# A change to a kernel

A Trainium2 kernel in raw Bass. Each change is traced through the code before it is run; then its result is given, and at the end why.

## The inputs

From the reference program:

~~~python
D_MODEL = 1024
BATCH = 1
SEQ = 512
DEPTH = 2
N_MIXERS = 3
D_FF = 2816
LN_EPS = 1e-5
ALPHA = (2 * DEPTH) ** 0.25
BETA = (8 * DEPTH) ** -0.25
GRID_W = 64
NA_HEADS = 16
NA_HEAD_DIM = D_MODEL // NA_HEADS
NA_ROWS = 8
NA_COLS = 16
NA_QB = 16
HGRN_HEAD_DIM = 128
HGRN_HEADS = D_MODEL // HGRN_HEAD_DIM
HGRN_CHUNK = 64
S5_GROUP_CH = 16
S5_STATE = 64
S5_GROUPS = D_MODEL // S5_GROUP_CH
S5_GROUP_BLOCK = 16
N_NA_LAYERS = (DEPTH + N_MIXERS - 1) // N_MIXERS
N_HGRN_LAYERS = (DEPTH + N_MIXERS - 2) // N_MIXERS
N_S5_LAYERS = (DEPTH + N_MIXERS - 3) // N_MIXERS
kernel_name = 'hybrid_na_hgrn2_s5_macaron_deepnorm_encoder'
_drawn_inputs = setup_inputs
def setup_inputs(seed: int = 0) -> dict:
    key = jax.random.key(seed)
    ks = jax.random.split(key, 24)
    d = D_MODEL
    def nrm(k, shape, s):
        return jax.random.normal(k, shape, jnp.float32) * s
    s5_shape = (N_S5_LAYERS, 2, S5_GROUPS, S5_STATE)
    n_idx = jnp.arange(S5_STATE, dtype=jnp.float32)
    return {
        'x': nrm(ks[0], (BATCH, SEQ, d), 1.0),
        'c': nrm(ks[1], (BATCH, d), 1.0),
        'ada_w': nrm(ks[2], (DEPTH, d, 9 * d), d ** -0.5),
        'ada_b': nrm(ks[3], (DEPTH, 9 * d), 0.01),
        'ln_g': 1.0 + nrm(ks[4], (DEPTH, 3, d), 0.01),
        'ln_b': nrm(ks[5], (DEPTH, 3, d), 0.01),
        'ffn_w_in': nrm(ks[6], (DEPTH, 2, d, 2 * D_FF), d ** -0.5),
        'ffn_w_out': nrm(ks[7], (DEPTH, 2, D_FF, d), BETA * D_FF ** -0.5),
        'na_w_qkv': nrm(ks[8], (N_NA_LAYERS, d, 3 * d), d ** -0.5),
        'na_rpb': nrm(ks[9], (N_NA_LAYERS, NA_HEADS, 2 * NA_ROWS - 1, 2 * NA_COLS - 1), 0.1),
        'na_w_out': nrm(ks[10], (N_NA_LAYERS, d, d), BETA * d ** -0.5),
        'hgrn_w_in': nrm(ks[11], (N_HGRN_LAYERS, d, 5 * d), d ** -0.5),
        'hgrn_lb_logits': nrm(ks[12], (2, DEPTH, d), 0.1),
        'hgrn_norm_g': 1.0 + nrm(ks[13], (N_HGRN_LAYERS, d), 0.01),
        'hgrn_w_out': nrm(ks[14], (N_HGRN_LAYERS, d, d), BETA * d ** -0.5),
        's5_a_re': -0.5 + nrm(ks[15], s5_shape, 0.01),
        's5_a_im': math.pi * n_idx + nrm(ks[16], s5_shape, 0.01),
        's5_log_dt': jax.random.uniform(ks[17], (N_S5_LAYERS, 2, S5_GROUPS), jnp.float32, math.log(1e-3), math.log(1e-1)),
        's5_b_re': nrm(ks[18], (N_S5_LAYERS, S5_GROUPS, S5_STATE, S5_GROUP_CH), (2 * S5_GROUP_CH) ** -0.5),
        's5_b_im': nrm(ks[19], (N_S5_LAYERS, S5_GROUPS, S5_STATE, S5_GROUP_CH), (2 * S5_GROUP_CH) ** -0.5),
        's5_c_re': nrm(ks[20], (N_S5_LAYERS, S5_GROUPS, S5_GROUP_CH, S5_STATE), S5_STATE ** -0.5),
        's5_c_im': nrm(ks[21], (N_S5_LAYERS, S5_GROUPS, S5_GROUP_CH, S5_STATE), S5_STATE ** -0.5),
        's5_d': nrm(ks[22], (N_S5_LAYERS, d), 1.0),
        's5_w_out': nrm(ks[23], (N_S5_LAYERS, d, 2 * d), BETA * d ** -0.5),
    }
def setup_inputs(seed=0):
    import zlib
    import numpy as np
    out = dict(_drawn_inputs(seed))
    spreads = {}
    factors = {'ada_b': 7.337, 'na_rpb': 8.0, 'hgrn_lb_logits': 8.0, 'hgrn_norm_g': 8.0}
    for name, (base, spread) in spreads.items():
        noise = np.random.default_rng([zlib.crc32(name.encode()), seed]).standard_normal(out[name].shape)
        drawn = base * np.exp(spread * noise) if base else spread * noise
        out[name] = jnp.asarray(drawn.astype(out[name].dtype))
    for name, factor in factors.items():
        out[name] = (out[name] * factor).astype(out[name].dtype)
    return out
~~~

## The kernel

This version passes the check below. Parts that the changes do not touch are left out, as marked.

~~~python
from contextlib import ExitStack
import concourse.bass as bass
from concourse import mybir
class Phase:
    def __init__(self, kind, iters, body, kt, ffn=None, layer=None, sub=None, half=None, tile0=0, mixer=None, last=False,
                 per_tile=1, ln=None):
        self.kind, self.iters, self.body, self.kt = kind, iters, body, kt
        self.ffn, self.layer, self.sub, self.half, self.tile0 = ffn, layer, sub, half, tile0
        self.mixer, self.last, self.per_tile, self.ln = mixer, last, per_tile, ln
        self.ada = None
class AdaRide:
    def __init__(self, n, ride0, layer, half0, start=0):
        self.n, self.ride0, self.layer, self.half0, self.start = n, ride0, layer, half0, start
P = 128
# ... lines 15 to 21 left out
T = 512
D = 1024
KT = D // P
F = 2816
FT = F // P
LAYERS = 2
MODS = 9
# ... lines 29 to 33 left out
HD = D // NA_HEADS
# ... lines 35 to 37 left out
KEYS = ROWS * KW
KEY_START = [0, 8, 24, 32]
# ... lines 40 to 46 left out
HG_BANK = [0, 1, 2, 0, 1]
MIX_OUT_BANK = [[0, 1, 2, 4], [5, 0, 1, 2]]
CH = 64
NCH = T // CH
HALF_PAIRS = [12, 10]
NLN = 6
PIPELINED = ("na", "hg")
# ... lines 54 to 64 stand in the diff
        self.w_hi_done = sem("w_hi_done")
        self.w_lo_done = sem("w_lo_done")
        self.unit_done = sem("unit_done")
        self.pair_free = sem("pair_free")
        self.silu_done = sem("silu_done")
# ... lines 70 to 89 left out
        self.norm_done = sem("norm_done")
        self.h_hi_done = sem("h_hi_done")
        self.h32_done = sem("h32_done")
        self.h_ready = sem("h_ready")
# ... lines 94 to 97 left out
        self.vec_mm = sem("vec_mm")
# ... lines 99 to 104 left out
        self.xt_done = sem("xt_done")
        self.ada_step = sem("ada_step")
        self.acc_out_ready = sem("acc_out_ready")
        self.ada_reduced = sem("ada_reduced")
# ... lines 109 to 174 left out
        self.boot_loaded = [sem(f"boot_loaded{s}") for s in range(8)]
        self.ada_loaded = [sem(f"ada_loaded{s}") for s in range(4)]
        self.tab_loaded = [sem(f"tab_loaded{s}") for s in range(2)]
def plan_phases():
    phases = []
    def add(**k):
        phases.append(Phase(**k))
    for ffn in range(4):
        layer, sub = ffn // 2, ffn % 2
        for half, pairs in enumerate(HALF_PAIRS):
            add(kind="in", ffn=ffn, layer=layer, sub=sub, half=half, iters=pairs // 2, body=4, kt=KT, tile0=half * HALF_PAIRS[0])
            add(kind="out", ffn=ffn, layer=layer, sub=sub, half=half, iters=KT // 2, body=4, kt=pairs // 2, tile0=half * HALF_PAIRS[0],
                last=half == 1, per_tile=2, ln=[0, 2, 3, 5][ffn])
# ... lines 188 to 195 left out
        phases[n].ada = AdaRide(m, ride - start, layer, half[layer] - start, start)
# ... lines 197 to 217 left out
def build(nc, x_in, c_in, ada_w, ada_b, ln_g, ln_b, ffn_w_in, ffn_w_out, na_w_qkv, na_rpb, na_w_out,
          hgrn_w_in, hgrn_lb_logits, hgrn_norm_g, hgrn_w_out, out):
    phases = plan_phases()
    ctx = ExitStack()
    with ctx:
        def sb(name, shape, dt=F32, where=ctx):
            return where.enter_context(nc.sbuf_tensor(name, shape, dt))
        sb("lead", [P, 96])
        x = sb("x", [P, KT, T])
        h_hi = sb("h_hi", [P, KT, T], F32R)
        h_lo = sb("h_lo", [P, KT, T], F32R)
        raw = [sb(f"raw{s}", [P, KT, P]) for s in range(4)]
        w_hi = [sb(f"w_hi{s}", [P, KT, P], F32R) for s in range(4)]
# ... lines 231 to 237 left out
        h32 = [sb(f"h32_{i}", [P, T]) for i in range(2)]
        ident = sb("ident", [P, P])
        mean_w = sb("mean_w", [P, P])
        head_w = sb("head_w", [P, P])
        one = sb("one", [P, 1])
# ... lines 243 to 245 left out
        c_silu = sb("c_silu", [P, KT])
        mods = sb("mods", [P, LAYERS, MODS, KT])
        A = sb("A", [P, NLN, KT])
        B = sb("B", [P, NLN, KT])
        M = sb("M", [P, NLN, KT])
        AG = sb("AG", [P, NLN, KT])
        AB = sb("AB", [P, NLN, KT])
        lb = sb("lb", [P, 2, KT])
        lb1 = sb("lb1", [P, 2, KT])
        small = sb("small", [P, 4, 2 * KT])
        sb("gap", [P, 112])
# ... lines 257 to 263 stand in the diff
            g_hi = sb("g_hi", [P, HALF_PAIRS[0], T], F32R, where=reg)
            g_lo = sb("g_lo", [P, HALF_PAIRS[0], T], F32R, where=reg)
# ... lines 266 to 273 stand in the diff
            ona_lo = sb("ona_lo", [P, KT, T], F32R, where=reg)
            q_sb = sb("q_sb", [P, GRID, ROWS], where=reg)
            k_sb = sb("k_sb", [P, ROWS, GRID], where=reg)
            v_win = sb("v_win", [P, CB, ROWS, KW], where=reg)
            v_key = sb("v_key", [P, CB * 2, P], where=reg)
            tab = [sb(f"tab{i}", [P, ROWS, TAB_C], where=reg) for i in range(2)]
            bias = [sb(f"bias{i}", [P, 3, KEYS], where=reg) for i in range(2)]
# ... lines 281 to 288 left out
        reg = ExitStack()
        with reg:
# ... lines 291 to 293 left out
            w_hi.append(sb("w_hi4", [P, KT, P], F32R, where=reg))
# ... lines 295 to 323 left out
        ps = ctx.enter_context(nc.psum_tensor("ps", [P, 8, 512], F32))
        S = Semaphores(lambda name: ctx.enter_context(nc.semaphore(name)))
# ... lines 326 to 332 left out
        ada = ada_w.rearrange("l (k p) n -> l k p n", p=P)
        def unit_of(ph, i, s):
            return ph.u0 + ph.body * i + s
        def source(ph, i, s):
# ... lines 337 to 346 left out
            k0 = ph.tile0 + (s % 2) * ph.kt
# ... lines 348 to 356 left out
        def drive(eng, convert, finish, end, after, ride=None):
            for n, ph in enumerate(phases):
                def steps(i):
# ... lines 360 to 385 left out
                if nxt is not None and nxt.body == 5:
                    convert(nxt, 0, 4)
        def ph_h(ph):
            return [0, 2, 3, 5][ph.ffn]
        def g_base(ph):
            return phases[ph.n - 1].p0
        @block.sync
        def _(sp):
            def load(ph, i, s):
                slot_free(sp, S.w_lo_done, ph, i, s)
                if ph.kind == "hg" and s == 4 and isinstance(i, int):
                    sp.wait_ge(S.unit_done, ph.u0)
                sp.dma_start(raw[s][:, 0:ph.kt, :], source(ph, i, s)).then_inc(S.w_loaded[s], 16)
            def ada_loads(ph, i, s):
                ride = i + ph.ada.ride0
                if not (isinstance(ride, int) and ride == 0):
                    if s == 3:
                        sp.wait_ge(S.acc_out_ready, ride + BOOT_Q)
                    else:
                        sp.wait_ge(S.ada_step, (ride - 1) * (KT - 1) + (BOOT_STEPS + 2 * s + 2))
                sp.dma_start(ada_raw[s][:], ada[ph.ada.layer, 2 * s:2 * s + 2, :, bass.ds((i + ph.ada.half0) * HM, HM)].rearrange("k p n -> p k n")
                             ).then_inc(S.ada_loaded[s], 16)
            def tab_loads(i):
                for hp in range(2):
                    if not isinstance(i, int):
                        sp.wait_ge(S.bias_done, i * 2 + hp - 1)
# ... lines 412 to 455 stand in the diff
                    sp.wait_ge(S.unit_done, ph.u0)
                    tab_loads(0)
                with sp.Fori(1, ph.iters) as i:
                    for s in range(ph.body):
                        load(ph, i, s)
                        if ph.ada is not None:
                            ada_loads(ph, i, s)
                    if ph.kind == "na":
                        tab_loads(i)
                nxt = phases[n + 1] if n + 1 < len(phases) else None
                for s in range(4):
                    if nxt is not None and s < nxt.body:
                        load(nxt, 0, s)
                    if nxt is not None and nxt.ada is not None and nxt.ada.start == 0:
                        ada_loads(nxt, 0, s)
                if nxt is not None and nxt.body == 5:
                    load(nxt, 0, 4)
            for t in range(T // P):
                sp.wait_ge(S.fin_left, t + 1)
                sp.wait_ge(S.fin_right, t + 1)
                sp.dma_start(out[0, t * P:(t + 1) * P, :], x_tok[:, t, :]).then_inc(S.out_done, 16)
            sp.wait_ge(S.out_done, 16 * (T // P))
        @block.scalar
        def _(act):
            def convert(ph, i, s):
                act.wait_ge(S.w_loaded[s], lot(ph, i, s))
                slot_free(act, S.unit_done, ph, i, s)
                nc.scalar.activation(w_hi[s][:, 0:ph.kt, :], raw[s][:, 0:ph.kt, :], ACT.Copy).then_inc(S.w_hi_done, 1)
            def finish(ph, i, s):
# ... lines 485 to 497 left out
                if ph.kind == "na":
                    if s == 0:
# ... lines 500 to 502 left out
                        nc.scalar.activation(q_sb[:, ::-1, ::-1].rearrange("p c r -> p r c"), ps[:, 0, :].rearrange("p (r c) -> p r c", r=ROWS),
                                             ACT.Copy, scale=HD ** -0.5).then_inc(S.q_ready, 1)
                        if not (isinstance(i, int) and i == 0):
                            keys_turned(i - 1)
                    if s == 2:
# ... lines 508 to 511 left out
                        for cb in range(CB):
                            k0 = KEY_START[cb]
# ... lines 514 to 521 left out
            def hgrn_step(ph, i, s):
                later = not (isinstance(i, int) and i == 0)
                bank = ps[:, HG_BANK[s], :]
                if s in (0, 1):
# ... lines 526 to 528 left out
                    nc.scalar.activation(f_sig[s][:], bank, ACT.Sigmoid).then_inc(S.ev_done, 1)
# ... lines 530 to 533 left out
                if s == 2:
# ... lines 535 to 538 left out
                    nc.scalar.activation(v_raw[:], bank, ACT.Copy).then_inc(S.ev_done, 1)
                    for d in range(2):
# ... lines 541 to 545 left out
                        nc.scalar.activation(lg[d][:], lg[d][:], ACT.Exp, scale=-1.0).then_inc(S.e2_done, 1)
                if s == 3:
# ... lines 548 to 553 left out
                    nc.scalar.activation(q_sig[:], bank, ACT.Sigmoid).then_inc(S.ev_done, 1)
# ... lines 555 to 558 left out
                if s == 4:
# ... lines 560 to 563 left out
                    nc.scalar.activation(gt_sig[:], bank, ACT.Sigmoid).then_inc(S.ev_done, 1)
# ... lines 565 to 582 left out
            def root(j, heads_gated):
                act.wait_ge(S.qs_done, heads_gated)
                act.wait_ge(S.ms_mm, j + 1)
                nc.scalar.activation(q_sig[:], ps[:, 3, :], ACT.Ln, bias=eps_col[:]).then_inc(S.lnv_done, 1)
                act.wait_ge(S.lnv_done, j + 1)
                nc.scalar.activation(q_sig[:], q_sig[:], ACT.Exp, scale=-0.5).then_inc(S.hrstd_done, 1)
            def exponent(j, hp):
                act.wait_ge(S.neg_done, j * 2 + hp + 1)
                for cb in range(CB):
                    ins = nc.scalar.activation(p_sb[hp][:, cb], p_sb[hp][:, cb], ACT.Exp,
                                               bias=p_neg[hp][:, cb:cb + 1], accum_out=p_sum[hp][:, cb:cb + 1])
# ... lines 594 to 602 left out
            def end(ph, i):
                if ph.kind == "na" and isinstance(i, int) and i == ph.iters - 1:
                    keys_turned(i)
                    second_turned(i)
                if ph.kind == "hg" and isinstance(i, int) and i == ph.iters - 1:
                    for d in range(2):
# ... lines 609 to 616 stand in the diff
                    if n * KT + k >= 2:
                        act.wait_ge(S.h_ready, n * KT + k - 1)
                    nc.scalar.activation(h32[k % 2][:], x[:, k, :], ACT.Identity, bias=B[:, n, k:k + 1],
                                         scale=A[:, n, k:k + 1]).then_inc(S.h32_done, 1)
            def after(ph, nxt):
                if ph.kind != "out" or not ph.last:
                    return
                n = ph.ln
                if nxt is not None and nxt.body > 3:
                    convert(nxt, 0, 3)
# ... lines 627 to 630 left out
                if n < NLN - 1:
                    make_h(n + 1)
                else:
                    for k in range(KT):
                        act.wait_ge(S.norm_done, (n + 1) * KT + k + 1)
                        nc.scalar.activation(x[:, k, :], x[:, k, :], ACT.Identity, bias=AB[:, n, k:k + 1],
                                             scale=AG[:, n, k:k + 1]).then_inc(S.fin_done, 1)
                    for t in range(T // P):
                        act.wait_ge(S.fin_mm, 2 * t + 1)
                        nc.scalar.activation(x_tok[:, t, 0:D // 2], ps[:, 2 * t, :], ACT.Copy).then_inc(S.fin_left, 1)
            def x_across(k):
# ... lines 642 to 668 stand in the diff
            count = {"cols": 0}
            def col(ins):
                count["cols"] += 1
                ins.then_inc(S.cols, 1)
                dve.wait_ge(S.cols, count["cols"])
            def convert(ph, i, s):
                dve.wait_ge(S.w_hi_done, unit_of(ph, i, s) + 1)
                nc.vector.tensor_tensor(w_lo[s][:, 0:ph.kt, :], raw[s][:, 0:ph.kt, :], w_hi[s][:, 0:ph.kt, :].bitcast(F32),
                                        ALU.subtract).then_inc(S.w_lo_done, 1)
            def finish(ph, i, s):
                if ph.kind == "in" and s % 2 == 1:
# ... lines 680 to 682 left out
                    nc.vector.tensor_tensor(g32[par][:], s_tmp[par][:], ps[:, s, :], ALU.mult).then_inc(S.pair_free, 1)
                    dve.wait_ge(S.pair_free, pair + 3)
                    nc.vector.tensor_scalar(g_hi[:, bass.ds(i * 2 + par, 1)], g32[par][:], 1.0, None, ALU.mult).then_inc(S.g_hi_done, 1)
# ... lines 686 to 688 left out
                if ph.kind == "out" and s % ph.per_tile == ph.per_tile - 1:
# ... lines 690 to 693 left out
                    bank = MIX_OUT_BANK[i][s] if ph.mixer is not None else 4 + j % 2
                    xo = x[:, bass.ds(tile, 1)]
                    if not ph.last:
                        if ph.ln > 0:
                            dve.wait_ge(S.x_ready, KT * ph.ln)
                        nc.vector.scalar_tensor_tensor(out=xo, in0=ps[:, bank, :], scalar=m[:, bass.ds(tile, 1)], in1=xo,
                                                       op0=ALU.mult, op1=ALU.add).then_inc(S.y_read, 1)
                    else:
# ... lines 702 to 706 left out
                        nc.vector.scalar_tensor_tensor(out=zt[j % 2][:], in0=ps[:, bank, :], scalar=m[:, bass.ds(tile, 1)],
                                                       in1=xo, op0=ALU.mult, op1=ALU.add).then_inc(S.y_read, 1)
                        dve.wait_ge(S.y_read, tile + ph.y0 + 3)
                        nc.vector.tensor_scalar(xo, zt[j % 2][:], 1.0, None, ALU.mult).then_inc(S.x_copied, 1)
# ... lines 711 to 731 left out
            def add_bias(j, hp):
# ... lines 733 to 745 left out
                nc.vector.tensor_scalar(p_neg[hp][:], p_max[hp][:], -1.0, None, ALU.mult).then_inc(S.neg_done, 1)
# ... lines 747 to 754 left out
            def attended(j):
# ... lines 756 to 759 left out
                nc.vector.tensor_scalar(ona_hi[:, bass.ds(j, 1)], zt[0][:], 1.0, None, ALU.mult).then_inc(S.o_hi_done, 1)
# ... lines 761 to 783 left out
            def hgrn_step(i, s):
# ... lines 785 to 797 left out
                if s == 3:
                    for d in range(2):
# ... lines 800 to 802 left out
                        nc.vector.tensor_tensor(kk[d][:], kk[d][:], lg[d][:], ALU.mult).then_inc(S.kk_done, 1)
# ... lines 804 to 807 left out
                    for d in range(2):
                        n = i * 2 + d
                        dve.wait_ge(S.e1_done, n + 1)
                        nc.vector.tensor_tensor(e1[d][:], q_raw[:], e1[d][:], ALU.mult).then_inc(S.qq_done, 1)
                if s == 4 and later:
                    normed(i - 1)
            def forget(i, d):
                n = i * 2 + d
                dve.wait_ge(S.ev_done, i * 5 + d + 1)
                nc.vector.tensor_scalar(f_sig[d][:], f_sig[d][:], lb1[:, d, bass.ds(i, 1)], lb[:, d, bass.ds(i, 1)],
                                        ALU.mult, ALU.add).then_inc(S.f_done, 1)
# ... lines 819 to 821 left out
                nc.vector.tensor_scalar(kk[d][:], f_sig[d][:], -1.0, 1.0, ALU.mult, ALU.add).then_inc(S.k1_done, 1)
            def decay(i, d):
# ... lines 824 to 827 left out
                nc.vector.tensor_tensor_scan(out=cum[d][:, ::step], data0=keep[d][:, ::step], data1=lg[d][:, ::step],
                                             initial=0.0, op0=ALU.mult, op1=ALU.add).then_inc(S.cum_done, 1)
# ... lines 830 to 832 left out
                last = (CH - 1) * (1 - d)
# ... lines 834 to 856 left out
            def states(j, d):
# ... lines 858 to 861 left out
                for m, ch in enumerate(order[:-1]):
# ... lines 863 to 865 left out
                    else:
                        dve.wait_ge(S.st_done, n * (NCH - 1) + m)
                        nc.vector.scalar_tensor_tensor(out=st[d][:, m], in0=st[d][:, m - 1], scalar=gam[d][:, ch:ch + 1],
                                                       in1=new, op0=ALU.mult, op1=ALU.add).then_inc(S.st_done, 1)
            def normed(j):
                dve.wait_ge(S.hrstd_done, j + 1)
                nc.vector.tensor_tensor(on[:], ps[:, 7, :], q_sig[:], ALU.mult).then_inc(S.n1_done, 1)
                dve.wait_ge(S.n1_done, j + 1)
                dve.wait_ge(S.gs_done, j + 1)
                nc.vector.scalar_tensor_tensor(out=on[:], in0=on[:], scalar=vec[:, 2, bass.ds(j, 1)], in1=gt[:],
                                               op0=ALU.mult, op1=ALU.mult).then_inc(S.n2_done, 1)
                dve.wait_ge(S.n2_done, j + 1)
                nc.vector.tensor_scalar(ohg_hi[:, bass.ds(j, 1)], on[:], 1.0, None, ALU.mult).then_inc(S.hhi_done, 1)
# ... lines 879 to 910 stand in the diff
                c0, c1 = h0 * HT, (h0 + len(rows)) * HT
                dve.wait_ge(S.ada_reduced, ph.ada.ride0 + ph.iters + BOOT_Q)
                nc.vector.tensor_tensor(mods[:, layer].rearrange("p a b -> p (a b)")[:, c0:c1],
                                        ps[:, 7, layer * MODS * KT + c0:layer * MODS * KT + c1], vec[:, layer, c0:c1],
# ... lines 915 to 926 stand in the diff
                sc = mods[:, layer, 3 * sub + 1]
                sh = mods[:, layer, 3 * sub]
                t = small[:, 2, 0:KT]
                col(nc.vector.tensor_scalar(t, sc, 1.0, None, ALU.add))
                col(nc.vector.tensor_tensor(A[:, n], g, t, ALU.mult))
                col(nc.vector.tensor_tensor(t, b, t, ALU.mult))
                col(nc.vector.tensor_tensor(B[:, n], t, sh, ALU.add))
            def scale(n, layer, sub):
                col(nc.vector.tensor_scalar(M[:, n], mods[:, layer, 3 * sub + 2], 1.0 if sub == 1 else 0.5, None, ALU.mult))
            def low_parts(n, k):
                dve.wait_ge(S.h32_done, n * KT + k + 1)
                nc.vector.tensor_tensor(h_lo[:, k, :], h32[k % 2][:], h_hi[:, k, :].bitcast(F32), ALU.subtract).then_inc(S.h_ready, 1)
            def after(ph, nxt):
                if ph.ada is not None:
                    take_mods(ph)
                    if ph.n == 0:
                        scale(0, 0, 0)
                    if ph.n == 2:
                        columns(1, 0, 1)
                        scale(1, 0, 1)
                        columns(2, 0, 2)
                        scale(2, 0, 2)
                    if ph.n == 6:
                        columns(3, 1, 0)
                        scale(3, 1, 0)
# ... lines 952 to 962 left out
                def normalise(k):
# ... lines 964 to 967 left out
                    nc.vector.tensor_tensor(x[:, k, :], x[:, k, :], ps[:, 7, :], ALU.mult).then_inc(S.norm_done, 1)
# ... lines 969 to 972 left out
                nc.vector.tensor_tensor(tok[:, 1], tok[:, 0], tok[:, 0], ALU.mult).then_inc(S.tok_done, 1)
# ... lines 974 to 992 left out
                for k in range(2, KT):
                    normalise(k)
                    if n < NLN - 1:
                        low_parts(n + 1, k - 2)
                if n < NLN - 1:
                    low_parts(n + 1, KT - 2)
                    low_parts(n + 1, KT - 1)
                else:
                    for t in range(T // P):
                        dve.wait_ge(S.fin_mm, 2 * t + 2)
                        nc.vector.tensor_copy(x_tok[:, t, D // 2:D], ps[:, 2 * t + 1, :]).then_inc(S.fin_right, 1)
            nc.vector.memset(one[:], 1.0).then_inc(S.const_done, 1)
            nc.vector.memset(eps_col[:], EPS).then_inc(S.const_done, 1)
            nc.vector.memset(mean_w[:], 1.0 / D).then_inc(S.pair_free, 2)
# ... lines 1007 to 1010 left out
            for dr in range(2):
# ... lines 1012 to 1014 left out
                col(nc.vector.tensor_tensor(mx, l0, l1, ALU.max))
                col(nc.vector.tensor_tensor(small[:, 0, dr * KT:(dr + 1) * KT], l0, mx, ALU.subtract))
                lb_in = nc.vector.tensor_tensor(small[:, 1, dr * KT:(dr + 1) * KT], l1, mx, ALU.subtract)
                if dr == 0:
# ... lines 1019 to 1056 stand in the diff
                ride_ada(phases[0], 0, s)
            drive(dve, convert, finish, end, after, ride_ada)
        @block.gpsimd
        def _(pool):
            nc.gpsimd.memset(ident[:], 0.0).then_inc(S.hconst, 1)
            pool.wait_ge(S.hconst, 1)
            nc.gpsimd.affine_select(out=ident[:], in_=ident[:], compare_op=ALU.not_equal, fill=1.0, base=0,
# ... lines 1064 to 1075 left out
            def next_residual(n):
                for k in range(KT):
                    pool.wait_ge(S.h32_done, (n + 1) * KT + k + 1)
                    nc.gpsimd.tensor_scalar(x[:, k, :], x[:, k, :], AG[:, n, k:k + 1], AB[:, n, k:k + 1],
                                            ALU.mult, ALU.add).then_inc(S.x_ready, 1)
# ... lines 1081 to 1140 left out
            def gates(i):
                later = not (isinstance(i, int) and i == 0)
                pool.wait_ge(S.ev_done, i * 5 + 4)
                nc.gpsimd.tensor_tensor(q_raw[:], q_raw[:], q_sig[:], ALU.mult).then_inc(S.qs_done, 1)
# ... lines 1145 to 1147 left out
                nc.gpsimd.tensor_tensor(gt[:], gt_raw[:], gt_sig[:], ALU.mult).then_inc(S.gs_done, 1)
                for d in range(2):
# ... lines 1150 to 1156 left out
                    nc.gpsimd.tensor_tensor(part(qg[d][:]), part(e1[d][:]),
                                            gam[d][:, lo:lo + NCH - 1].rearrange("p (a b) -> p a b", b=1).to_broadcast([P, NCH - 1, CH]),
                                            ALU.mult).then_inc(S.qg_done, 1)
# ... lines 1160 to 1192 left out
        def _(pe):
# ... lines 1194 to 1205 left out
            def first_units(ph, banks, n, free=None):
                for k in range(KT):
                    pe.wait_ge(S.h_hi_done, n * KT + k + 1)
# ... lines 1209 to 1217 left out
                for s, bank in enumerate(banks):
                    for k in range(KT):
                        if s == 0:
                            pe.wait_ge(S.h_ready, n * KT + k + 1)
                        ins = nc.tensor.matmul(ps[:, bank, :], w_hi[s][:, k, :], h_lo[:, k, :], start=False, stop=k == KT - 1)
                    ins.then_inc(S.unit_done, 1)
            def out_part(ph, s, ks, bank_free=None):
                hi, lo, ready = (ona_hi, ona_lo, S.o_ready) if ph.mixer == "na" else (ohg_hi, ohg_lo, S.ho_ready)
                bank = MIX_OUT_BANK[0][s]
# ... lines 1227 to 1236 left out
            def token_sums(bank, src, first):
                for b in range(T // P):
                    ins = nc.tensor.matmul(ps[:, bank, b:b + 1], src[:, b * P:(b + 1) * P], mean_w[:, 0:1], start=first and b == 0,
                                           stop=not first and b == T // P - 1, skip_group_check=True)
                return ins
            def spread(bank, row):
                for b in range(T // P):
                    ins = nc.tensor.matmul(ps[:, bank, b * P:(b + 1) * P], tok[:, row, b:b + 1].to_broadcast([P, P]), ident[:],
# ... lines 1245 to 1251 left out
            def keep_busy(ph, times):
                moving = ona_hi if ph.mixer == "na" else ohg_hi if ph.mixer == "hg" else g_hi
                for _ in range(times):
                    nc.tensor.matmul(ps[:, 3, :], w_hi[0][:, 0, :], moving[:, 0, :], start=True, stop=True)
            def statistics(ph):
# ... lines 1257 to 1262 left out
                pe.wait_ge(S.mean_taken, n + 1)
                spread(6, 0).then_inc(S.mean_spread, 1)
                keep_busy(ph, 1)
                pe.wait_ge(S.rstd_done, n + 1)
# ... lines 1267 to 1285 stand in the diff
                for k in range(h * HT, (h + 1) * HT):
                    if k >= 3:
                        pe.wait_ge(S.xt_done, k - 2)
# ... lines 1289 to 1308 stand in the diff
                    pe.wait_ge(S.mods_taken, ph.ada.n)
                for k in range(HT):
                    at = (i + ph.ada.half0) * HT + ph.ada.layer * MODS * KT + k
                    ins = nc.tensor.matmul(ps[:, 7, bass.ds(at, 1)], acc_out[:, k * P:(k + 1) * P], one[:], start=True, stop=True)
                ins.then_inc(S.ada_reduced, 1)
            def keys(j):
# ... lines 1315 to 1317 left out
                for w in range(CB * 2):
                    src = v_win[:, w // 2].rearrange("p a b -> p (a b)")[:, (w % 2) * P:(w % 2 + 1) * P]
                    ins = nc.tensor.transpose(ps[:, 5 + w // 4, (w % 4) * P:(w % 4 + 1) * P], src, ident[:])
# ... lines 1321 to 1330 left out
            def scores(i):
# ... lines 1332 to 1340 left out
                for cb in range(CB):
                    k0 = KEY_START[cb]
# ... lines 1343 to 1378 left out
            def hgrn(j, part):
# ... lines 1380 to 1417 left out
                if part == 3:
                    if not first:
                        pe.wait_ge(S.n1_done, j)
                    for d in range(2):
                        n = j * 2 + d
                        pe.wait_ge(S.am_ready, n + 1)
                        for b in range(T // P):
                            c = slice(b * P, (b + 1) * P)
                            nc.tensor.matmul(ps[:, 7, c], v_tok[:, c], am[d][:, c], start=d == 0 and b == 0, stop=False,
                                             skip_group_check=True)
                    for d in range(2):
# ... lines 1429 to 1431 left out
                        for m, ch in enumerate(order[1:]):
                            pe.wait_ge(S.st_done, n * (NCH - 1) + m + 1)
                            ins = nc.tensor.matmul(ps[:, 7, ch * CH:(ch + 1) * CH], st[d][:, m], qg[d][:, ch * CH:(ch + 1) * CH],
                                                   start=False, stop=d == 1 and m == NCH - 2, skip_group_check=True)
# ... lines 1436 to 1439 left out
            pe.wait_ge(S.const_done, 3)
            pe.wait_ge(S.c_in, 16 * 3)
            nc.tensor.transpose(ps[:, 6, 2 * P:2 * P + 48], vrow[0:48, 2, :], ident[0:48, 0:48]).then_inc(S.vec_mm, 1)
            pe.wait_ge(S.silu_c, 1)
            pe.wait_ge(S.small_in, 16 * 4)
# ... lines 1445 to 1471 stand in the diff
                    def units(i):
                        if ph.half == 0 and isinstance(i, int) and ph.n == 0:
                            pe.wait_ge(S.pair_free, 2)
                        elif ph.half == 0 and isinstance(i, int):
                            first_units(ph, range(4), ph_h(ph), ph.p0)
                        else:
                            for s in range(4):
                                if s % 2 == 0:
                                    pe.wait_ge(S.pair_free, i * 2 + (ph.p0 + s // 2 + 1))
                                unit(ph, i, s, s, h_hi, h_lo, None, True, True)
                        if ph.ada is not None and not (isinstance(i, int) and i < ph.ada.start):
# ... lines 1483 to 1512 left out
                if ph.kind == "na":
# ... lines 1514 to 1532 left out
                    last, nxt = ph.iters - 1, phases[ph.n + 1]
# ... lines 1534 to 1545 left out
                if ph.kind == "hg":
# ... lines 1547 to 1568 left out
                    last, nxt = ph.iters - 1, phases[ph.n + 1]
# ... lines 1570 to 1611 left out
~~~

## The check

Each version is built for the chip and then run in the instruction-level simulator with its race detector on. The run must end, and the outputs must be finite and agree with the reference within bounds. A version can fail by a data race, a semaphore race, a deadlock, NaN or inf, wrong values, a read of memory that it has not written, or a refusal by the build. The simulator fills memory that was never written with NaN and refuses most reads of bytes that still belong to an earlier tile.

## Change 1, to the kernel above

~~~diff
--- before.py
+++ after.py
@@ -54,11 +54,11 @@
 DVE_CENTRED = 4
 HM = D // 2
 HT = HM // P
-BOOT_Q = 4
-BOOT_COLS = D // BOOT_Q
-BOOT_KT = BOOT_COLS // P
-BOOT_DVE = 6
-BOOT_STEPS = BOOT_Q * (BOOT_DVE - 1)
+BOOT_K0 = [0, 4, 6, 8]
+BOOT_DVE = [8, 7, 7]
+BOOT_BASE = [0, 7, 13]
+BOOT_Q = 3
+BOOT_STEPS = 19
 X_BANK = [4, 5, 3]
 class Semaphores:
     def __init__(self, sem):
@@ -257,7 +257,7 @@
         reg = ExitStack()
         with reg:
             x_tok = sb("x_tok", [P, T // P, D], where=reg)
-            boot = [sb(f"boot{i}", [P, 2, 2, BOOT_COLS], where=reg) for i in range(8)]
+            boot = [sb(f"boot{i}", [P, D], where=reg) for i in range(8)]
             vrow = sb("vrow", [P, 3, P], where=reg)
         reg = ExitStack()
         with reg:
@@ -266,8 +266,8 @@
             s_tmp = [sb(f"s_tmp{i}", [P, T], where=reg) for i in range(2)]
             g32 = [sb(f"g32_{i}", [P, T], where=reg) for i in range(2)]
             ada_raw = [sb(f"ada_raw{i}", [P, 2, HM], where=reg) for i in range(4)]
-            acc = sb("acc", [P, HM], where=reg)
-            acc_out = sb("acc_out", [P, HM], where=reg)
+            acc = sb("acc", [P, D], where=reg)
+            acc_out = sb("acc_out", [P, D], where=reg)
         reg = ExitStack()
         with reg:
             ona_hi = sb("ona_hi", [P, KT, T], F32R, where=reg)
@@ -412,44 +412,49 @@
                     sp.dma_start(tab[hp][:].rearrange("p a b -> p (a b)"),
                                  bass.AP(tensor=table, offset=i * (2 * (RPB_R + 1) * TAB_C) + hp * (RPB_R + 1) * TAB_C,
                                          ap=[[1, QB], [TAB_C, ROWS], [1, ROWS * TAB_C]])).then_inc(S.tab_loaded[hp], 16)
-            def boot_load(q, j):
-                if q >= 2 and j == 0:
-                    sp.wait_ge(S.ada_reduced, q - 1)
-                b = (4 * q + j) % 8
-                for row in range(2):
-                    src = ada[0, 2 * j + row, :, 0:2 * D].rearrange("p (m q c) -> p m q c", m=2, q=BOOT_Q)
-                    sp.dma_start(boot[b][:, row], src[:, :, q, :]).then_inc(S.boot_loaded[b], 16)
+            def boot_load(q, row):
+                k0, k1 = BOOT_K0[q], BOOT_K0[q + 1]
+                src = ada[0, row, :, 0:2 * D].rearrange("p (m c) -> p m c", m=2)[:, :, k0 * P:k1 * P]
+                if q == 0:
+                    b, dst = row, boot[row][:]
+                else:
+                    b = (q - 1) * 4 + row // 2
+                    dst = boot[b][:, (row % 2) * HM:(row % 2 + 1) * HM]
+                    if row == 0 and q == 1:
+                        sp.wait_ge(S.ada_step, 4)
+                    elif row == 0:
+                        sp.wait_ge(S.acc_out_ready, 1)
+                sp.dma_start(dst.rearrange("p (m c) -> p m c", m=2), src).then_inc(S.boot_loaded[b], 16)
             def x_load(h):
                 c = slice(h * HM, (h + 1) * HM)
                 sp.dma_start(x_tok[:, :, c], x_in[0, :, c].rearrange("(t p) d -> p t d", p=P)).then_inc(S.x_loaded[h], 16)
             sp.dma_start(vrow[40:48, 2, :], c_in.rearrange("b (r p) -> (b r) p", p=P)).then_inc(S.c_in, 16)
             sp.dma_start(vrow[0:8, 2, :], hgrn_norm_g.rearrange("l (r p) -> (l r) p", p=P)).then_inc(S.c_in, 16)
             sp.dma_start(vrow[8:40, 2, :], hgrn_lb_logits.rearrange("a l (r p) -> (a l r) p", p=P)).then_inc(S.c_in, 16)
-            for j in range(3):
-                boot_load(0, j)
+            for row in range(4):
+                boot_load(0, row)
+            x_load(0)
             sp.dma_start(vrow[0:72, 0, :], ada_b[0].rearrange("(r p) -> r p", p=P)).then_inc(S.small_in, 16)
             sp.dma_start(vrow[0:72, 1, :], ada_b[1].rearrange("(r p) -> r p", p=P)).then_inc(S.small_in, 16)
             sp.dma_start(vrow[72:120, 0, :], ln_g.rearrange("l s (r p) -> (l s r) p", p=P)).then_inc(S.small_in, 16)
             sp.dma_start(vrow[72:120, 1, :], ln_b.rearrange("l s (r p) -> (l s r) p", p=P)).then_inc(S.small_in, 16)
-            boot_load(0, 3)
-            x_load(0)
+            for row in range(4, 8):
+                boot_load(0, row)
             load(phases[0], 0, 0)
             load(phases[0], 0, 1)
-            for j in range(4):
-                boot_load(1, j)
+            x_load(1)
+            for row in range(8):
+                boot_load(1, row)
             load(phases[0], 0, 2)
-            x_load(1)
+            load(phases[0], 0, 3)
+            for row in range(8):
+                boot_load(2, row)
             sp.wait_ge(S.tab_zero, 1)
             sp.dma_start(table[:].rearrange("h r c -> (h r) c").rearrange("(a b) c -> a (b c)", b=2), zsum[:, 0:2 * TAB_C]).then_inc(S.tab_init, 16)
-            for j in range(4):
-                boot_load(2, j)
-            load(phases[0], 0, 3)
-            for j in range(4):
-                boot_load(3, j)
+            for s in range(4):
+                ada_loads(phases[0], 0, s)
             sp.wait_ge(S.tab_init, 16)
             sp.dma_start(table[:, 0:RPB_R, 16:16 + RPB_C], na_rpb[0]).then_inc(S.tab_in, 16)
-            for s in range(4):
-                ada_loads(phases[0], 0, s)
             for n, ph in enumerate(phases):
                 if ph.kind == "na":
                     sp.wait_ge(S.tab_in, 16)
@@ -609,8 +614,8 @@
                         hgrn_keys(i, d)
                     square(i)
                     root(i, ph.iters)
-            def make_h(n, ks=range(KT)):
-                for k in ks:
+            def make_h(n):
+                for k in range(KT):
                     act.wait_ge(S.norm_done, n * KT + k + 1)
                     nc.scalar.activation(h_hi[:, k, :], x[:, k, :], ACT.Identity, bias=B[:, n, k:k + 1],
                                          scale=A[:, n, k:k + 1]).then_inc(S.h_hi_done, 1)
@@ -642,27 +647,33 @@
                 act.wait_ge(S.xt_mm, k + 1)
                 nc.scalar.activation(x[:, k, :], ps[:, X_BANK[k % 3], :], ACT.Copy, scale=ALPHA).then_inc(S.xt_done, 1)
             def boot_h(q):
-                act.wait_ge(S.xt_done, BOOT_KT * (q + 1))
-                make_h(0, range(BOOT_KT * q, BOOT_KT * (q + 1)))
+                ks = range(BOOT_K0[q], BOOT_K0[q + 1])
+                act.wait_ge(S.xt_done, ks[-1] + 1)
+                for k in ks:
+                    act.wait_ge(S.norm_done, k + 1)
+                    nc.scalar.activation(h_hi[:, k, :], x[:, k, :], ACT.Identity, bias=B[:, 0, k:k + 1],
+                                         scale=A[:, 0, k:k + 1]).then_inc(S.h_hi_done, 1)
+                for k in ks:
+                    if k >= 2:
+                        act.wait_ge(S.h_ready, k - 1)
+                    nc.scalar.activation(h32[k % 2][:], x[:, k, :], ACT.Identity, bias=B[:, 0, k:k + 1],
+                                         scale=A[:, 0, k:k + 1]).then_inc(S.h32_done, 1)
             act.wait_ge(S.vec_done, 1)
             nc.scalar.activation(c_silu[:], ps[:, 6, 2 * P + 40:2 * P + 48], ACT.Silu).then_inc(S.silu_c, 1)
             act.wait_ge(S.lb_act, 1)
             nc.scalar.activation(small[:, 0], small[:, 0], ACT.Exp)
             nc.scalar.activation(small[:, 1], small[:, 1], ACT.Exp).then_inc(S.lb_act, 1)
-            x_across(0)
-            x_across(1)
+            for k in range(4):
+                x_across(k)
             convert(phases[0], 0, 0)
+            convert(phases[0], 0, 1)
             boot_h(0)
-            x_across(2)
-            x_across(3)
-            convert(phases[0], 0, 1)
-            boot_h(1)
-            convert(phases[0], 0, 2)
             for k in range(4, KT):
                 x_across(k)
+            convert(phases[0], 0, 2)
+            convert(phases[0], 0, 3)
+            boot_h(1)
             boot_h(2)
-            convert(phases[0], 0, 3)
-            boot_h(3)
             drive(act, convert, finish, end, after)
         @block.vector
         def _(dve):
@@ -879,32 +890,35 @@
                 dve.wait_ge(S.hhi_done, j + 1)
                 nc.vector.tensor_tensor(ohg_lo[:, bass.ds(j, 1)], on[:], ohg_hi[:, bass.ds(j, 1)].bitcast(F32),
                                         ALU.subtract).then_inc(S.ho_ready, 1)
-            def ada_steps(slot, steps, k, w, row, last, arrived):
+            def ada_steps(slot, steps, k, w, row, last, arrived, width=HM):
                 dve.wait_ge(*arrived)
                 if k == 0:
                     if not (isinstance(slot, int) and slot == 0):
                         dve.wait_ge(S.acc_out_ready, slot)
-                    nc.vector.tensor_scalar(acc[:], w, c_silu[:, row:row + 1], None, ALU.mult).then_inc(S.ada_step, 1)
+                    nc.vector.tensor_scalar(acc[:, 0:width], w, c_silu[:, row:row + 1], None, ALU.mult).then_inc(S.ada_step, 1)
                     return
                 dve.wait_ge(S.ada_step, steps + k)
                 if k < last:
-                    nc.vector.scalar_tensor_tensor(out=acc[:], in0=w, scalar=c_silu[:, row:row + 1], in1=acc[:],
+                    nc.vector.scalar_tensor_tensor(out=acc[:, 0:width], in0=w, scalar=c_silu[:, row:row + 1], in1=acc[:, 0:width],
                                                    op0=ALU.mult, op1=ALU.add).then_inc(S.ada_step, 1)
                     return
                 if not (isinstance(slot, int) and slot == 0):
                     dve.wait_ge(S.ada_reduced, slot)
-                nc.vector.scalar_tensor_tensor(out=acc_out[:], in0=w, scalar=c_silu[:, row:row + 1], in1=acc[:],
+                nc.vector.scalar_tensor_tensor(out=acc_out[:, 0:width], in0=w, scalar=c_silu[:, row:row + 1], in1=acc[:, 0:width],
                                                op0=ALU.mult, op1=ALU.add).then_inc(S.acc_out_ready, 1)
             def ride_ada(ph, i, s):
                 ride = i + ph.ada.ride0
                 for k in (2 * s, 2 * s + 1):
                     ada_steps(ride + BOOT_Q, ride * (KT - 1) + BOOT_STEPS, k, ada_raw[s][:, k % 2, :], k, KT - 1,
                               (S.ada_loaded[s], ride * 16 + 16))
-            def boot_steps(q):
-                for k in range(BOOT_DVE):
-                    b = (4 * q + k // 2) % 8
-                    ada_steps(q, q * (BOOT_DVE - 1), k, boot[b][:, k % 2].rearrange("p m c -> p (m c)"), k, BOOT_DVE - 1,
-                              (S.boot_loaded[b], 32 * (q // 2 + 1)))
+            def boot_steps(q, rows):
+                for k in rows:
+                    if q == 0:
+                        w, width, arrived = boot[k][:], D, (S.boot_loaded[k], 16)
+                    else:
+                        b = (q - 1) * 4 + k // 2
+                        w, width, arrived = boot[b][:, (k % 2) * HM:(k % 2 + 1) * HM], HM, (S.boot_loaded[b], 48)
+                    ada_steps(q, BOOT_BASE[q], k, w, k, BOOT_DVE[q] - 1, arrived, width)
             def take_mods(ph):
                 rows = range(ph.ada.start, ph.iters)
                 layer, h0 = ph.ada.layer, ph.ada.half0 + ph.ada.start
@@ -915,12 +929,12 @@
                                         ALU.add).then_inc(S.mods_taken, 1)
                 dve.wait_ge(S.mods_taken, ph.ada.n + 1)
             def boot_columns(q):
-                c = slice(q * BOOT_KT, (q + 1) * BOOT_KT)
+                c = slice(BOOT_K0[q], BOOT_K0[q + 1])
                 dve.wait_ge(S.ada_reduced, q + 1)
                 col(nc.vector.tensor_tensor(mods[:, 0, 0:2, c], ps[:, 7, 0:2 * KT].rearrange("p (m k) -> p m k", k=KT)[:, :, c],
                                             vec[:, 0, 0:2 * KT].rearrange("p (m k) -> p m k", k=KT)[:, :, c], ALU.add))
                 col(nc.vector.tensor_scalar(A[:, 0, c], mods[:, 0, 1, c], 1.0, 1.0 / ALPHA, ALU.add, ALU.mult))
-                nc.vector.tensor_copy(B[:, 0, c], mods[:, 0, 0, c]).then_inc(S.norm_done, BOOT_KT)
+                nc.vector.tensor_copy(B[:, 0, c], mods[:, 0, 0, c]).then_inc(S.norm_done, BOOT_K0[q + 1] - BOOT_K0[q])
             def columns(n, layer, sub):
                 g = vec[:, 0, 72 + (n - 1) * KT:72 + n * KT]
                 b = vec[:, 1, 72 + (n - 1) * KT:72 + n * KT]
@@ -1019,38 +1033,38 @@
                     col(lb_in)
             lb_in.then_inc(S.lb_act, 1)
             dve.wait_ge(S.silu_c, 1)
-            boot_steps(0)
+            boot_steps(0, range(8))
             dve.wait_ge(S.vec_mm, 2)
             for t in range(2):
                 ins = nc.vector.tensor_copy(vec[:, t, 0:120], ps[:, 6, t * P:t * P + 120])
             ins.then_inc(S.vec_done, 1)
             dve.wait_ge(S.vec_done, 2)
-            boot_columns(0)
             dve.wait_ge(S.lb_act, 2)
             col(nc.vector.tensor_tensor(small[:, 2], small[:, 0], small[:, 1], ALU.add))
             col(nc.vector.reciprocal(small[:, 3], small[:, 2]))
             col(nc.vector.tensor_tensor(lb[:].rearrange("p a b -> p (a b)"), small[:, 1], small[:, 3], ALU.mult))
             col(nc.vector.tensor_scalar(lb1[:], lb[:], -1.0, 1.0, ALU.mult, ALU.add))
             convert(phases[0], 0, 0)
+            boot_columns(0)
+            convert(phases[0], 0, 1)
             low_parts(0, 0)
             low_parts(0, 1)
-            convert(phases[0], 0, 1)
-            boot_steps(1)
-            boot_columns(1)
+            boot_steps(1, range(0, 4))
             low_parts(0, 2)
             low_parts(0, 3)
+            boot_steps(1, range(4, 7))
             convert(phases[0], 0, 2)
+            boot_columns(1)
+            convert(phases[0], 0, 3)
+            boot_steps(2, range(0, 4))
+            low_parts(0, 4)
+            low_parts(0, 5)
+            boot_steps(2, range(4, 7))
             col(nc.vector.tensor_scalar(AG[:], vec[:, 0, 72:120].rearrange("p (a b) -> p a b", b=KT), ALPHA, None, ALU.mult))
             col(nc.vector.tensor_scalar(AB[:], vec[:, 1, 72:120].rearrange("p (a b) -> p a b", b=KT), ALPHA, None, ALU.mult))
             col(nc.vector.tensor_copy(AG[:, NLN - 1], vec[:, 0, 112:120]))
             col(nc.vector.tensor_copy(AB[:, NLN - 1], vec[:, 1, 112:120]))
-            boot_steps(2)
             boot_columns(2)
-            low_parts(0, 4)
-            low_parts(0, 5)
-            convert(phases[0], 0, 3)
-            boot_steps(3)
-            boot_columns(3)
             low_parts(0, 6)
             low_parts(0, 7)
             for s in range(4):
@@ -1267,19 +1281,19 @@
                 spread(7, 3).then_inc(S.rstd_spread, 1)
                 keep_busy(ph, 9)
             def reduce_boot(q):
+                k0, n = BOOT_K0[q], BOOT_K0[q + 1] - BOOT_K0[q]
+                column = lambda k: (k // n) * KT + k0 + k % n
+                if q > 0:
+                    b = (q - 1) * 4 + 3
+                    pe.wait_ge(S.boot_loaded[b], 48)
+                    pe.wait_ge(S.norm_done, k0)
+                    for k in range(2 * n):
+                        nc.tensor.matmul(ps[:, 7, column(k):column(k) + 1], boot[b][:, HM + k * P:HM + (k + 1) * P], c_silu[:, KT - 1:KT],
+                                         start=k == 0, stop=False, skip_group_check=True)
                 pe.wait_ge(S.acc_out_ready, q + 1)
-                column = lambda k: (k // BOOT_KT) * KT + q * BOOT_KT + k % BOOT_KT
-                for k in range(2 * BOOT_KT):
-                    nc.tensor.matmul(ps[:, 7, column(k):column(k) + 1], acc_out[:, k * P:(k + 1) * P], one[:], start=k == 0, stop=False,
-                                     skip_group_check=True)
-                b = (4 * q + BOOT_DVE // 2) % 8
-                pe.wait_ge(S.boot_loaded[b], 32 * (q // 2 + 1))
-                for row in range(BOOT_DVE, KT):
-                    for k in range(2 * BOOT_KT):
-                        w = boot[b][:, row - BOOT_DVE, k // BOOT_KT, (k % BOOT_KT) * P:(k % BOOT_KT + 1) * P]
-                        last = row == KT - 1 and k == 2 * BOOT_KT - 1
-                        ins = nc.tensor.matmul(ps[:, 7, column(k):column(k) + 1], w, c_silu[:, row:row + 1], start=False, stop=last,
-                                               skip_group_check=True)
+                for k in range(2 * n):
+                    ins = nc.tensor.matmul(ps[:, 7, column(k):column(k) + 1], acc_out[:, k * P:(k + 1) * P], one[:],
+                                           start=q == 0 and k == 0, stop=k == 2 * n - 1, skip_group_check=True)
                 ins.then_inc(S.ada_reduced, 1)
             def x_turned(h):
                 pe.wait_ge(S.x_loaded[h], 16)
@@ -1289,20 +1303,24 @@
                     for t in range(T // P):
                         ins = nc.tensor.transpose(ps[:, X_BANK[k % 3], t * P:(t + 1) * P], x_tok[:, t, k * P:(k + 1) * P], ident[:])
                     ins.then_inc(S.xt_mm, 1)
-            def boot_unit(s, ks):
+            def boot_high(s, ks):
                 pe.wait_ge(S.w_lo_done, s + 1)
                 for k in ks:
                     pe.wait_ge(S.h_hi_done, k + 1)
                     nc.tensor.matmul(ps[:, s, :], w_hi[s][:, k, :], h_hi[:, k, :], start=k == 0, stop=False)
                     nc.tensor.matmul(ps[:, s, :], w_lo[s][:, k, :], h_hi[:, k, :], start=False, stop=False)
+            def boot_low(s, ks):
                 for k in ks:
                     pe.wait_ge(S.h_ready, k + 1)
                     ins = nc.tensor.matmul(ps[:, s, :], w_hi[s][:, k, :], h_lo[:, k, :], start=False, stop=k == KT - 1)
                 if ks[-1] == KT - 1:
                     ins.then_inc(S.unit_done, 1)
-            def boot_busy(bank, times):
+            def boot_idle(times):
                 for _ in range(times):
-                    nc.tensor.matmul(ps[:, bank, :], w_hi[0][:, 0, :], h_hi[:, 0, :], start=True, stop=True)
+                    nc.tensor.matmul(ps[:, 2, 0:P], ident[:], ident[:], start=True, stop=True)
+            def boot_busy(times):
+                for _ in range(times):
+                    nc.tensor.matmul(ps[:, 6, :], w_hi[0][:, 0, :], w_hi[0][:, 0:4, :], start=True, stop=True)
             def reduce_ada(ph, i):
                 pe.wait_ge(S.acc_out_ready, i + ph.ada.ride0 + BOOT_Q + 1)
                 if ph.ada.n > 0:
@@ -1445,27 +1463,32 @@
             for t in range(2):
                 ins = nc.tensor.transpose(ps[:, 6, t * P:t * P + 120], vrow[0:120, t, :], ident[0:120, 0:120])
             ins.then_inc(S.vec_mm, 1)
+            x_turned(0)
+            boot_idle(12)
             reduce_boot(0)
-            x_turned(0)
-            boot_unit(0, range(0, 2))
-            boot_unit(1, range(0, 2))
             pe.wait_ge(S.vec_done, 2)
-            boot_busy(6, 6)
+            pe.wait_ge(S.w_hi_done, 1)
+            boot_busy(6)
+            boot_high(0, range(0, 4))
+            boot_high(1, range(0, 4))
+            x_turned(1)
+            for s in range(2):
+                boot_low(s, range(0, 4))
+            boot_busy(4)
             reduce_boot(1)
-            boot_busy(6, 6)
-            boot_unit(0, range(2, 4))
-            boot_unit(1, range(2, 4))
-            x_turned(1)
-            boot_unit(2, range(0, 4))
+            boot_high(2, range(0, 4))
+            for s in range(3):
+                boot_high(s, range(4, 6))
+            pe.wait_ge(S.xt_done, KT)
+            boot_high(3, range(0, 6))
+            boot_low(2, range(0, 4))
+            boot_low(3, range(0, 4))
             reduce_boot(2)
-            boot_busy(6, 10)
-            for s in range(3):
-                boot_unit(s, range(4, 6))
-            reduce_boot(3)
-            pe.wait_ge(S.xt_done, KT)
-            boot_unit(3, range(0, 6))
             for s in range(4):
-                boot_unit(s, range(6, 8))
+                boot_low(s, range(4, 6))
+            for s in range(4):
+                boot_high(s, range(6, 8))
+                boot_low(s, range(6, 8))
             h_uses = 0
             for ph in phases:
                 if ph.kind == "in":
~~~

### Trace

**Step 1, the diff in order.**
- Constants: three boot parts, k ranges 0–3, 4–5, 6–7; `BOOT_DVE` 8/7/7, `BOOT_BASE` 0/7/13, `BOOT_STEPS` 19.
- `boot` becomes `[P, D]`×8; `acc` and `acc_out` widen to `D`.
- SP: new `boot_load`, new load order, waits on `ada_step` and `acc_out_ready`.
- ACT: `make_h` loses `ks`; `boot_h` is written out; x and convert are reordered.
- DVE: `ada_steps` gets `width`; `boot_steps(q, rows)`, `boot_columns` and the prologue order change.
- PE: `reduce_boot` (bank 7), `boot_high`/`boot_low` (banks 0–3), `boot_idle` (bank 2), `boot_busy` (bank 6) and a new order.

**Step 2, space and aliasing.** `boot` stays at 8×4096 = 32768 bytes. The first region is 16384 + 32768 + 1536 = 50688 bytes. In the FFN region `g_hi` and `g_lo` end at 49152, `s_tmp` at 53248, `g32` at 57344, `ada_raw` at 73728, `acc` now at 77824 and `acc_out` at 81920. Does anything used in the boot overlap? `boot` lies under `g_hi`/`g_lo` and `vrow` under `s_tmp0`. Those are first written in `finish`, after `unit_done`, and PE issues that increment behind `reduce_boot(2)` and its last read of `boot[7]`. The new bytes of `acc` and `acc_out` start above 73728, clear of `boot`. The region grows by 4096 bytes. The full total cannot be formed, because lines 231–323 are partly left out. The place of `zsum`, which the pool zeroes early, is not printed.

**Step 3, boot DMA shapes.** For q=0, `boot[row]` is viewed as 2×512 and the source slice is 4·128 = 512. For q=1 the range is 4..6, 256 columns, and the destination half of 512 is 2×256. q=2 has the same shape. Shapes agree.

**Step 4, boot slots reused.** q=1 writes `boot[0..3]`, which held q=0 rows 0–3. `sp.wait_ge(S.ada_step, 4)` stands before the first. Steps k=0..3 each add one, so 4 means all four reads ended. q=2 writes `boot[4..7]` after `acc_out_ready` 1, which is the k=7 step. Can the 16 and 48 waits be met by wrong increments? The first 16 on slots 0–3 is consumed before `ada_step` reaches 4. Slots 4–7 are consumed before `acc_out_ready` 1. Later waits ask for 48 = 16+32, the complete total, so no partial count passes even though two DMAs share the semaphore.

**Step 5, step counts.** q=0: k=0..6 make `ada_step` 7, and k=7 makes `acc_out_ready` 1. q=1: k=0 waits `acc_out_ready` 1 and makes 8; k=1 waits 7+1; k=6 waits 13 and `ada_reduced` 1, then gives `acc_out_ready` 2. q=2: base 13, k=6 waits 19 and `ada_reduced` 2, then gives 3. Ride 0: slot 3, k=1 waits 20, which its k=0 supplies. `reduce_ada` asks for 4. SP for ride 1 waits 19+2s+2, the count after row 2s+1. These all match.

**Step 6, bank 7 bits.** q=0 starts on column 0, then writes 1,2,3,8..11 with `start=False`; those bits are clear, so each overwrites. q=1 first uses row 7 with `start=k == 0`: column 4 clears the bank's bits, and 5, 12, 13 overwrite. Does this harm q=0's sums? Bits are cleared, not data, and `pe.wait_ge(S.norm_done, k0)` needs 4, which `boot_columns(0)` adds only after its PSUM read was waited on through `cols`. That wait also keeps the DVE read and the PE write of bank 7 apart. Then the `acc_out` matmuls find the bits set and add. q=2 waits for 6, given by `boot_columns(1)`. Columns 6, 7, 14, 15 complete the set. The Trainium skill's PSUM page gives exactly this clear-bits, add-or-overwrite rule.

**Step 7, operands of `reduce_boot`.** Row 7 lies at `HM + k*P` in `boot[3]` or `boot[7]`, guarded by 48. It is multiplied by `c_silu[:, 7:8]`, while DVE handles rows 0–6. For q=0 DVE handles all eight and PE adds none. `acc_out` slices reach 1024 for q=0, 512 for q=1; both are within what was written. No row is counted twice or missed.

**Step 8, units.** s=0 and s=1: high 0–3, low 0–3, high 4–5, low 4–5, high 6–7, low 6–7. s=2: high 0–5, low 0–5, then 6–7. s=3: the same coverage. `start` occurs only at k=0 and first; `stop` at low k=7. `unit_done` rises once per unit, in order 0..3. Bank 3 also serves x transposes k=2 and 5; `pe.wait_ge(S.xt_done, KT)` precedes `boot_high(3, ...)`.

**Step 9, filler matmuls.** `boot_idle` writes bank 2 with `ident`, and the later `start=k == 0` overwrites; nobody reads bank 2 between. `boot_busy` writes bank 6: has everyone read it? `vec_done` 2 follows the DVE copies, and DVE had waited `silu_c` 1, which follows the ACT read. `w_hi[0][:, 0:4, :]` is 4×128 = 512 F32R moving elements, contiguous, and `w_hi_done` 1 covers them. Its free shape is [4,128] against [512]; the counts agree.

**Step 10, deadlock walk.** PE turns x 0–3 as ACT frees banks, then `reduce_boot(0)` needs only DVE's eight steps, whose loads precede any SP wait of this part. ACT converts slots 0 and 1, loaded before SP's `ada_step` wait. DVE converts 0, does `boot_columns(0)`, converts 1, then low parts 0 and 1. ACT's h32 for k=2 needs `h_ready` 1, which is there. PE runs high 0–3 and `x_turned(1)`, then needs `h_ready` 4, which DVE gives after q=1 rows 0–3. DVE's k=6 wants `ada_reduced` 1: done. `convert` 2 wants `w_hi_done` 3, after x_across 4–7; PE has already issued `x_turned(1)`. `boot_columns(1)` wants `reduce_boot(1)`, whose inputs are ready.

**Step 11, the rest of the walk.** PE's high 4–5 needs `boot_h(1)`, which follows convert 3, and slot 3 loads before SP's q=2 wait. DVE's q=2 rows 0–3, low 4–5 and rows 4–6 need `ada_reduced` 2. PE's `reduce_boot(2)` needs low k 0–3, `w_lo_done` 4 and `acc_out_ready` 3, none behind it. `boot_columns(2)` then frees `boot_h(2)`, low 6–7 and PE's end. No cycle appears.

**Step 12, `h32` and columns.** k writes `h32[k % 2]` after `h_ready` k−1, the read of k−2. `norm_done` gets 4+2+2 = 8, so later `n * KT` counts stay right. `col` keeps its own count, so two fewer boot columns do not upset DVE; any wait by another engine on `cols` is not printed. `boot_columns(1)` writes `A[:, 0, 4:6]`, and `boot_h(0)` reads 0–3: disjoint.

**Step 13, moved `acc_out` against the mixers.** For phase 6's rides its first write is the last step of a ride, after phase 5's consumers (its unit matmuls), and `take_mods` waits `ada_reduced` before mixers follow. The exact mixer neighbours are not printed, so the printed lines show no conflict.

**Step 14, forecast.** No printed line yields a fault. The riskiest access is PE's early `start=True` write to bank 7 in `reduce_boot(1)`, ahead of its `acc_out_ready` wait; `pe.wait_ge(S.norm_done, k0)` closes it. What remains is the hidden layout above the old end of `acc_out`. The version is expected to pass.

Verdict before the run: it passes the check (chance of passing: 87 in 100).

### Result

The version passed the check.

## Why change 1 passed

A near version failed with a data race:

~~~text
PsumBankConflict: PSUM bank conflict (core 0): DVE READ(ps) and the earlier PE WRITE(ps) both use PSUM bank 6, partitions 0-31, and nothing orders them: the earlier instruction is PE instruction #31 and engine DVE is only synchronized with PE instructions through #3.
Prior Instruction I-7133 :  PE Matmult out=[dt.float32@ps_set+3456:[[4096, 128], [1, 128]]] in=[dt.float32@ident_set:[[128, 128], [1, 128]], dt.float32@ident_set:[[128, 128], [1, 128]]] start_tensor_calc=True stop_tensor_calc=True tile_size=(128, 128) tile_position=(0, 0) 
[cut]
~~~

From that version to this one:

~~~diff
--- before.py
+++ after.py
@@ -1318,5 +1318,5 @@
             def boot_idle(times):
                 for _ in range(times):
-                    nc.tensor.matmul(ps[:, 6, 3 * P:4 * P], ident[:], ident[:], start=True, stop=True)
+                    nc.tensor.matmul(ps[:, 2, 0:P], ident[:], ident[:], start=True, stop=True)
             def boot_busy(times):
                 for _ in range(times):
~~~

The place most easily broken is `boot_idle(12)`. PE issues it before `pe.wait_ge(S.vec_done, 2)`, while DVE may still be copying `ps[:, 6, t * P:t * P + 120]` into `vec`. In this version it writes `ps[:, 2, 0:P]`, a bank no printed line reads before `boot_high(2, range(0, 4))` overwrites it with `start=k == 0`.

The near version wrote `ps[:, 6, 3 * P:4 * P]`. The message's offset 3456 is 6·512 + 384, which is that slice. PE #31 is the last filler: 3 transposes into bank 6, 16 in `x_turned(0)`, 12 fillers. DVE "only synchronized with PE instructions through #3" fits `dve.wait_ge(S.vec_mm, 2)`, so the DVE read is likely the `vec` copy, though the message does not print that instruction.

Columns 384–511 and the copied columns are disjoint. The deciding rule, in the message and in the Trainium skill's PSUM page, goes by bank × 32-partition quadrant, not by address. That page reports `PSUM_COLLISION` for a TensorE write against a VectorE read at disjoint columns, so the near version would be at risk on a chip too (not run).

`boot_busy` does stay in bank 6, but it stands after `pe.wait_ge(S.vec_done, 2)`, which follows both copies.

The trace in hindsight. The forecast was right. Step 9 decided it: it put `boot_idle` in bank 2, found no reader there, and closed bank 6 for `boot_busy` with `vec_done` 2. Step 5's SP wait of `19+2s+2` holds only for s=0..2: for s=3 `ada_loads` waits for `acc_out_ready` at `ride + BOOT_Q`, which is 4 for ride 1 and is given by the last step of ride 0. The byte sums (50688, 81920), the step counts 7, 13 and 19, and the bank 7 columns all recount correctly.

Step 14 ranked bank 7 as the riskiest access. `norm_done` does guard it, but the near run broke at the bank of the unguarded filler, which step 9 had treated briefly.

Step 13 rested on left-out phase lines for "phase 5's consumers", and steps 2 and 14 left the hidden layout open. The pass settles those doubts for the simulator only.

To carry over. When filler matmuls are added to keep TensorE busy, check that their PSUM bank, not just their columns, has no reader or writer on another engine that is still unordered at that point in the PE queue. A filler placed before the wait for a bank's readers, and after the increment that those readers wait for, needs a different bank or quadrant from theirs, or a place behind that wait.
